# A change to a kernel

A Trainium2 kernel in raw Bass. Each change is traced through the code before it is run; then its result is given, and at the end why.

## The inputs

From the reference program:

~~~python
D_MODEL = 1024
BATCH = 1
SEQ = 256
DEPTH = 2
N_DENSE = (DEPTH + 1) // 2
N_MOE = DEPTH // 2
MLA_HEADS = 8
MLA_NOPE = 64
MLA_ROPE = 32
MLA_QK = MLA_NOPE + MLA_ROPE
MLA_V = 64
MLA_Q_RANK = D_MODEL // 4
MLA_KV_RANK = D_MODEL // 4
ROPE_BASE = 10000.0
Q_BLOCK = 128
GLA_HEADS = 4
GLA_DK = 64
GLA_DV = 128
GLA_GATE_RANK = 16
GLA_TAU = 16.0
GLA_CHUNK = 16
POOL_WINDOWS = (2, 4, 8, 16)
POOL_GROUP = 128
POOL_WIDTH = 4 * POOL_GROUP
N_BRANCH = 3
BRANCH_WIDTH = 512
D_FF = 2816
N_EXPERTS = 8
TOP_K = 2
D_EXPERT = 1408
EPS = 1e-6
IN_SPLITS = (MLA_Q_RANK, MLA_KV_RANK, MLA_ROPE,
             GLA_HEADS * GLA_DK, GLA_HEADS * GLA_DK, GLA_HEADS * GLA_DV, GLA_GATE_RANK, GLA_HEADS * GLA_DV,
             POOL_WIDTH, N_BRANCH * D_MODEL)
D_IN = sum(IN_SPLITS)
kernel_name = 'hybrid_mla_gla_pool_gated_moe'
_drawn_inputs = setup_inputs
def setup_inputs(seed: int = 0) -> dict:
    key = jax.random.key(seed)
    ks = jax.random.split(key, 32)
    f32 = jnp.float32
    def w(k, shape, fan_in):
        return jax.random.normal(k, shape, f32) * fan_in ** -0.5
    def gain(k, shape):
        return 1.0 + 0.05 * jax.random.normal(k, shape, f32)
    x = jax.random.normal(ks[0], (BATCH, SEQ, D_MODEL), f32)
    offset = jax.random.randint(ks[1], (BATCH, 1), 0, 1024, dtype=jnp.int32)
    positions = jnp.arange(SEQ, dtype=jnp.int32)[None, :] + offset
    return {
        'x': x,
        'positions': positions,
        'g_mix': gain(ks[2], (DEPTH, D_MODEL)),
        'w_in': w(ks[3], (DEPTH, D_MODEL, D_IN), D_MODEL),
        'g_cq': gain(ks[4], (DEPTH, MLA_Q_RANK)),
        'w_uq': w(ks[5], (DEPTH, MLA_Q_RANK, MLA_HEADS * MLA_QK), MLA_Q_RANK),
        'g_ckv': gain(ks[6], (DEPTH, MLA_KV_RANK)),
        'w_ukv': w(ks[7], (DEPTH, MLA_KV_RANK, MLA_HEADS * (MLA_NOPE + MLA_V)), MLA_KV_RANK),
        'g_qk_q': gain(ks[8], (DEPTH, MLA_QK)),
        'g_qk_k': gain(ks[9], (DEPTH, MLA_QK)),
        'w_gla_gate_up': w(ks[10], (DEPTH, GLA_GATE_RANK, GLA_HEADS * GLA_DK), GLA_GATE_RANK),
        'b_gla_gate': 0.1 * jax.random.normal(ks[11], (DEPTH, GLA_HEADS * GLA_DK), f32),
        'g_gla_out': gain(ks[12], (DEPTH, GLA_DV)),
        'w_pool': w(ks[13], (DEPTH, len(POOL_WINDOWS), POOL_GROUP, POOL_GROUP), POOL_GROUP),
        'pool_scale': gain(ks[14], (DEPTH, POOL_WIDTH)),
        'w_branch': w(ks[15], (DEPTH, N_BRANCH, BRANCH_WIDTH, D_MODEL), BRANCH_WIDTH),
        'w_out': w(ks[16], (DEPTH, D_MODEL, D_MODEL), D_MODEL),
        'g_ffn': gain(ks[17], (DEPTH, D_MODEL)),
        'w_ffn_gate': w(ks[18], (N_DENSE, D_MODEL, D_FF), D_MODEL),
        'w_ffn_up': w(ks[19], (N_DENSE, D_MODEL, D_FF), D_MODEL),
        'w_ffn_down': w(ks[20], (N_DENSE, D_FF, D_MODEL), D_FF),
        'w_router': w(ks[21], (N_MOE, D_MODEL, N_EXPERTS), D_MODEL),
        'w_exp_gate': w(ks[22], (N_MOE, N_EXPERTS, D_MODEL, D_EXPERT), D_MODEL),
        'w_exp_up': w(ks[23], (N_MOE, N_EXPERTS, D_MODEL, D_EXPERT), D_MODEL),
        'w_exp_down': w(ks[24], (N_MOE, N_EXPERTS, D_EXPERT, D_MODEL), D_EXPERT),
    }
def setup_inputs(seed=0):
    import zlib
    import numpy as np
    out = dict(_drawn_inputs(seed))
    spreads = {}
    factors = {'g_cq': 3.548, 'g_ckv': 2.795, 'g_qk_q': 4.46, 'g_qk_k': 4.525}
    for name, (base, spread) in spreads.items():
        noise = np.random.default_rng([zlib.crc32(name.encode()), seed]).standard_normal(out[name].shape)
        drawn = base * np.exp(spread * noise) if base else spread * noise
        out[name] = __import__('jax').numpy.asarray(drawn.astype(out[name].dtype))
    for name, factor in factors.items():
        out[name] = (out[name] * factor).astype(out[name].dtype)
    return out
~~~

## The kernel

This version passes the check below. Parts that the changes do not touch are left out, as marked.

~~~python
import concourse.bass as bass
from concourse import mybir
from contextlib import ExitStack
import numpy as np
D, T, DEPTH, P = 1024, 256, 2, 128
KD = D // P
TT = T // P
H, NOPE, ROPE, DV = 8, 64, 32, 64
QK = NOPE + ROPE
HALF = ROPE // 2
RANK = D // 4
KR = RANK // P
GH, GDK, GDV, GRANK, GC = 4, 64, 128, 16, 16
TAU = 16.0
LEVELS = 8
WINDOWS = (2, 4, 8, 16)
NG = len(WINDOWS)
NBR, BW = 3, 512
KB = BW // P
DFF, NE, DE = 2816, 8, 1408
EPS = 1e-6
ROPE_BASE = 10000.0
BIG = 1024.0
NEG = -1e30
C_Q, C_KV, C_KR = 0, RANK, 2 * RANK
C_GQ = C_KR + ROPE
C_GK = C_GQ + GH * GDK
C_GV = C_GK + GH * GDK
C_LR = C_GV + GH * GDV
C_OG = C_LR + GRANK
C_U = C_OG + GH * GDV
C_G = C_U + NG * P
UF = DE
FT = UF // P
GROUPS = [(0, 3), (3, 3), (6, 3), (9, 2)]
UNIT_LOADS = ["G0", "U0", "G1", "U1", "D0", "G2", "U2", "D1", "G3", "U3", "D2", "D3"]
NDENSE = DFF // UF
CAP = 96
PASSES = -(-T // CAP)
HALVES = 2 * len(UNIT_LOADS)
NSPLIT, ESPLIT = 3, 4
HALF_OF = {f"{c}{g}": 2 * UNIT_LOADS.index(f"{c}{g}") for c in "GUD" for g in range(len(GROUPS))}
# ... lines 43 to 49 stand in the diff
BATCH_AFTER = {j: k for k, j in enumerate((7, 8, 9, 10, 13, 14, 15, 16))}
TSLOTS = 5
LOGIT_BANKS = (6, 7)
EARLY, EARLY_PAIRS = 4, 3
LEAD_ZEROS = (3, 3, 2)
DB = 4
ROWS_DONE = NE + 1
def expert_after(e, j):
    what = list(EXPERT_AFTER.get(j, ()))
    if e == 0 and j == INFO_AFTER:
        what.append(("info", 0))
    if e in BATCH_IN and j in BATCH_AFTER:
        what.append(("gather", BATCH_AFTER[j]))
    return what
def rest_after(e, j):
    last = ("gu", len(GROUPS) - 1)
    late = ("gu", 0) if e == 0 else None
    what = [x for x in expert_after(e, j) if x not in (last, late)]
    what += [x for x in expert_after(e, j - 1) if x == late]
    return what + [x for x in expert_after(e, j + 1) if x == last]
def high_after(e, j):
    what = expert_after(e, j)
    return sorted(what, key=lambda x: x[0] == "gu") if e == 0 else what
def place_aux():
    where, count = {}, [0, 0]
    def take(key, bank):
        where[key] = (bank, count[bank])
        count[bank] += 1
    for e in range(NE):
        for j in range(HALVES):
            for what, x in expert_after(e, j):
                if what == "info":
                    take(("info", 0), 0)
                elif what == "tr":
                    take(("tr", e, x), x % 2)
                elif what == "gather":
                    for part in range(2):
                        take(("gather", BATCH_IN[e], x, part), part)
    return where, count
AUX, AUX_USES = place_aux()
def aux_use(r, *key):
    bank, n = AUX[key]
    return bank, AUX_USES[bank] * r + n
SLOT, NSLOT = 3072, 4
GB = P * max(n for _, n in GROUPS)
MB = 256
PIECES = 4
PARAMS = [("g_mix", DEPTH * KD), ("g_ffn", DEPTH * KD), ("g_cq", DEPTH * KR), ("g_ckv", DEPTH * KR),
          ("b_gla_gate", DEPTH * 2), ("g_gla_out", DEPTH), ("pool_scale", DEPTH * NG),
          ("g_qk_q", DEPTH), ("g_qk_k", DEPTH)]
PCOL, NPAR = {}, 0
for _n, _k in PARAMS:
    PCOL[_n] = NPAR
    NPAR += _k
LOADS = (["va", "vb", "cq", "ckv", "gq", "gk", "uq", "ukv", "oga", "ogb", "ua", "ub"]
         + [f"g{i}" for i in range(5)] + ["pool"] + [f"g{i}" for i in range(5, 12)]
         + ["br00", "br01", "br20", "br21", "br10", "br11"] + ["out0", "out2", "out1", "out3"])
NL = len(LOADS)
LAST_USE = {"uq": "q11", "ukv": "kv11", "pool": "pl1"}
W_IN = {"va": (C_GV, 256), "vb": (C_GV + 256, 272), "cq": (C_Q, 256), "ckv": (C_KV, 288), "gq": (C_GQ, 256), "gk": (C_GK, 256),
        "oga": (C_OG, 512), "ogb": (C_OG, 512), "ua": (C_U, 256), "ub": (C_U + 256, 256)}
GATE_LOADS = [f"g{i}" for i in range(12)]
BRANCH_LOADS = [f"br{n}{hf}" for n in (0, 2, 1) for hf in range(2)]
OUT_LOADS = [f"out{m}" for m in (0, 2, 1, 3)]
SPLIT = list(W_IN) + GATE_LOADS + BRANCH_LOADS + OUT_LOADS
SPLIT_NO = {name: i for i, name in enumerate(SPLIT)}
READER = {**{x: x for x in W_IN}, "ckv": "ckv1", "ogb": "og1", "vb": "vb1", **{x: f"b{x[2]}{x[3]}1" for x in BRANCH_LOADS},
          "out2": "w01", "out3": "w11"}
HALF_K = {"oga": 0, "ogb": 1}
PIECE_WORDS = {x: KD // (2 if x in HALF_K else 1) // PIECES * W_IN[x][1] if x in W_IN else 512 for x in SPLIT}
OPEN = ["oga"] + [f"g{i}" for i in range(0, 12, 2)] + ["out0", "out1"]
USED = [PIECES if x in OPEN else PIECES - 1 for x in SPLIT]
FIRST_ZEROS, MORE_ZEROS = 13, 5
assert len(UNIT_LOADS) % NSLOT == 0
def filled(segment, s):
    mixer, per = len(range(s, NL, NSLOT)), len(UNIT_LOADS) // NSLOT
    return [0, 0, mixer, NDENSE * per][segment]
def half_place(j):
    i = j // 2
    half = 0 if UNIT_LOADS[i][0] == "D" else j % 2
# ... lines 130 to 155 left out
def hybrid_trunk(nc, A, out):
# ... lines 157 to 161 left out
    with ctx:
# ... lines 163 to 168 left out
        def sem(name):
            if name not in sems:
                sems[name] = ctx.enter_context(nc.semaphore(name))
            return sems[name]
# ... lines 173 to 223 left out
        psel, _, pall = over(("psel", [P, TT, NE, CAP], F32R), ("qk_mid", [P, 512], F32), ("pall", [P, TT, NE, CAP], F32R))
# ... lines 225 to 266 left out
        def by_row(ap, n):
            return ap.unsqueeze(2).broadcast_to([P, TT, n])
        def every(ap, n):
            return ap.unsqueeze(1).broadcast_to([ap.shape[0], n, T])
# ... lines 271 to 279 left out
        slots = sb("slots", [P, CAP])
# ... lines 281 to 295 left out
        spare = sb("spare", [P, 2, TT, NE])
        rw = sb("rw", [P, NE])
# ... lines 298 to 344 left out
        def round_hi(act, u, j, kind, n):
# ... lines 346 to 349 left out
            if not isinstance(uses, int) or uses > 1:
# ... lines 351 to 371 left out
        def wait_aux_free(eng, b, n):
            if not isinstance(n, int) or n > 0:
# ... lines 374 to 398 left out
        def _(sp):
# ... lines 400 to 454 left out
            def unit_loads(kind, wg, wu, wd, x, uo):
                wg, wu, wd = wg[x], wu[x], wd[x]
                for i, name in enumerate(UNIT_LOADS):
# ... lines 458 to 462 left out
                    elif isinstance(uo, int) and uo == 0:
# ... lines 464 to 478 left out
            for i, name in enumerate(LOADS):
# ... lines 480 to 482 left out
                if i == 2:
# ... lines 484 to 486 left out
                    for x, g in enumerate(("g_qk_q", "g_qk_k")):
                        for L in range(DEPTH):
                            sp.dma_start(grope[:, x, L, :], A[g][L:L + 1, NOPE:QK].broadcast_to([P, ROPE]))\
# ... lines 490 to 509 left out
        def _(pe):
# ... lines 511 to 601 left out
            def zeros(n, b):
                for _ in range(n):
                    pe.matmul(PS[:, b, :], zb[:, :], zb[:, :].unsqueeze(1).broadcast_to([P, 4, P]), start=True, stop=True,
# ... lines 605 to 857 left out
            def dense(u, first=False):
# ... lines 859 to 871 left out
                for j in range(HALVES):
# ... lines 873 to 879 left out
                    if name[0] == "D":
                        if first and name == "D0" and j % 2 == 0:
# ... lines 882 to 886 left out
                            for b in range(4, 8):
                                pe.matmul(PS[:, b, :], zb[:, :], zb[:, :].unsqueeze(1).broadcast_to([P, 4, P]), start=True,
# ... lines 889 to 986 left out
            def row_info(r):
                b, uses = aux_use(r, "info", 0)
                pe.wait_ge(sem("pall_ready"), 2 * r + 2)
                pe.wait_ge(sem("wsel_ready"), 1)
                wait_aux_free(pe, b, uses)
                for e in range(NE):
                    for a in range(TT):
                        mm = pe.matmul(PS[0:CAP, 4 + b, RW * e:RW * (e + 1)], pall[:, a, e, :], wsel[:, a, e, :],
# ... lines 995 to 1005 left out
            def row_scales(r):
# ... lines 1007 to 1013 left out
                if isinstance(r, int):
# ... lines 1015 to 1017 left out
            def expert(r, e, n):
# ... lines 1019 to 1046 left out
                for j in range(HALVES):
# ... lines 1048 to 1053 left out
                    if name[0] == "D":
# ... lines 1055 to 1057 left out
                        if name == "D0" and j % 2 == 0 and not (isinstance(n, int) and n == 0):
                            pe.wait_ge(sem("first_ready"), n)
                            pe.wait_ge(sem("second_ready"), n)
                        if name == "D0" and j % 2 == 0 and isinstance(n, int) and n == 0:
# ... lines 1062 to 1072 left out
                    else:
                        up = name[0] == "U"
                        if j % 2 == 0 and not up and (g >= 2 or not (isinstance(n, int) and n == 0)):
# ... lines 1076 to 1090 left out
            def one_pass(r):
                n = r * NE
                if not isinstance(r, int):
                    pe.wait_ge(sem("first_ready"), n)
                    pe.wait_ge(sem("second_ready"), n)
                pe.wait_ge(sem("psel_ready"), 4 * r + 2)
                for pair in range(KD // 2):
                    early = isinstance(r, int) and pair < EARLY_PAIRS
# ... lines 1099 to 1108 left out
        def _(pool):
# ... lines 1110 to 1126 left out
            def select(t, pattern, base, cm, fill, op=ALU.is_ge):
                step(pool.affine_select(out=t, in_=t, compare_op=op, fill=fill, base=base, pattern=pattern,
                                        channel_multiplier=cm))
            select(maskc[:, 0:P], [[-1, P]], 0, 1, NEG)
            select(maskc[:, 2 * P:3 * P], [[-1, P]], 0, 1, NEG)
            for v in range(1, LEVELS - 1):
                r = 1 << (v - 1)
                x = qkd[:, 0, (v - 1) * 64:v * 64]
                x3 = x.rearrange("p (m r) -> p m r", r=r)
                select(x3, [[-2 * r, 64 // r], [0, r]], 0, 1, 0.0)
                select(x3, [[2 * r, 64 // r], [0, r]], r - 1, -1, 0.0)
                step(pool.tensor_copy(lower[:, v - 1, :].rearrange("p (n m) -> p n m", m=64),
                                      x.unsqueeze(1).broadcast_to([P, 4, 64])))
            pool.iota(cnt[:, :], pattern=[[1, PADW]], base=1, channel_multiplier=0).then_inc(sem("iotas"), 1)
            pool.iota(sloti[:, :], pattern=[[1, CAP]], base=0, channel_multiplier=0).then_inc(sem("iotas"), 1)
            pool.iota(toki[:, :], pattern=[[P, TT]], base=0, channel_multiplier=1).then_inc(sem("iotas"), 1)
            for L in range(DEPTH):
                for x in ("gq", "gk"):
                    _, _, free, n = use(L, x)
                    pool.wait_ge(free, n + 1)
                def decayed(v):
                    pool.wait_ge(sem("upper_exp"), level(L, v))
                    if v > 2:
                        _, f, _, n = use(L, f"v{v - 2}c1")
                        pool.wait_ge(f, n + 1)
                    x, w = halves(qkd[:, v % 2, :], v), halves(wexp[:, v % 2, :], v)
                    q_, k_ = (halves(y[:, :, :].rearrange("p d t -> p (d t)"), v) for y in (gq, gk))
                    if v > 1:
                        pool.wait_ge(sem("lower_exp"), (LEVELS - 1) * L + v - 1)
                        pool.tensor_tensor(x[:, :, 0, :], k_[:, :, 0, :], w[:, :, 0, :], MUL).then_inc(sem("keys_decayed"), 1)
                    pool.tensor_tensor(x[:, :, 1, :], q_[:, :, 1, :], w[:, :, 1, :], MUL).then_inc(sem("qkd_ready"), 1)
                decayed(1), decayed(2)
                for x in ("ua", "ub"):
                    _, _, free, n = use(L, x)
                    pool.wait_ge(free, n + 1)
                if L == 0:
                    pool.wait_ge(sem("windows"), 1)
                W = PADW + T
                step(pool.tensor_tensor(pwa[:, :, 1:W], u[:, :, 1:W], u[:, :, 0:W - 1], ADD))
                step(pool.tensor_tensor(pwb[:, 1:, 3:W], pwa[:, 1:, 3:W], pwa[:, 1:, 1:W - 2], ADD))
                step(pool.tensor_tensor(pwa[:, 2:, 7:W], pwb[:, 2:, 7:W], pwb[:, 2:, 3:W - 4], ADD))
                step(pool.tensor_tensor(pwb[:, 3, 15:W], pwa[:, 3, 15:W], pwa[:, 3, 7:W - 8], ADD))
                for g, w in enumerate(WINDOWS):
                    win = (pwa if g % 2 == 0 else pwb)[:, g, :]
                    step(pool.tensor_tensor(win[:, PADW:2 * PADW], win[:, PADW:2 * PADW], winf[:, g, :], MUL))
                    step(pool.tensor_scalar(win[:, PADW:W], win[:, PADW:W], 1.0 / w, None, MUL))
                    pool.tensor_tensor(u[:, g, PADW:W], win[:, PADW:W], u[:, g, PADW:W], SUB).then_inc(sem("pooled"), 1)
                _, f, _, n = use(L, "pt7")
                pool.wait_ge(f, n + 1)
                pool.memset(attn[:, :, :], 0.0).then_inc(sem("attn_clear"), 1)
                for v in range(3, LEVELS + 1):
                    decayed(v)
            _, f, _, n = use(DEPTH - 1, "pl1")
            pool.wait_ge(f, n + 1)
            step(pool.memset(tri, 1.0))
            pool.affine_select(out=tri, in_=tri, compare_op=ALU.is_ge, fill=0.0, base=-1, pattern=[[1, P]],
                               channel_multiplier=-1).then_inc(sem("tri_ready"), 1)
            y = out.rearrange("b (a p) d -> p (b a) d", p=P)
            for a in range(TT):
                for c in range(2):
                    _, _, free, n = use(DEPTH - 1, f"w{c}{a}")
                    pool.wait_ge(free, n + 1)
                pool.dma_start(y[:, a, :], x_tok[:, a, :]).then_inc(sem("residual_out"), 16)
            pool.wait_ge(sem("residual_out"), 16 * TT)
            def rows_added(r):
                pool.wait_ge(sem("rows_known"), r + 1)
                for e in range(NE):
                    n = r * NE + e
                    pool.wait_ge(sem("first_ready"), n + 1)
                    if e < NE - 1:
                        pool.wait_ge(sem("second_ready"), n + 1)
                    if r or e:
                        pool.wait_ge(sem("rows_added"), 16 * (ROWS_DONE * r + e))
                    if e < NE - 1:
                        pool.indirect_dma_start(out.rearrange("b t d -> (b t) d"), bass.IndirectOffsetOnAxis(row_of[0:CAP, e:e + 1], 0),
                                                ye[0:CAP, e % 2, :], None, compute_op=ADD).then_inc(sem("rows_added"), 16)
                        continue
                    for c in range(2):
                        if c:
                            pool.wait_ge(sem("second_ready"), n + 1)
# ... lines 1207 to 1219 stand in the diff
            act.dma_start(gain, A["g_mix"][0:1, :].broadcast_to([P, D])).then_inc(sem("gain_in"), 16)
            act.wait_ge(sem("rows_clear"), 1)
            for name, n in PARAMS:
                r0 = PCOL[name]
                wide = QK if name in ("g_qk_q", "g_qk_k") else P
                src = A[name] if wide == QK else A[name].rearrange("l (k p) -> (l k) p", p=P)
                act.dma_start(rows[r0:r0 + n, 0:wide], src).then_inc(sem("params_in"), 16)
            act.dma_start(wgu[:, :, :], A["w_gla_gate_up"].rearrange("l r c -> r l c")).then_inc(sem("gu_in"), 16)
            act.dma_start(wr[:, :, :], A["w_router"][0].rearrange("(k p) e -> p k e", p=P)).then_inc(sem("router_in"), 16)
            def full(L, name):
                bank, f, free, n = use(L, name)
                act.wait_ge(f, n + 1)
                return bank, free
            def freed(L, name):
                _, _, free, n = use(L, name)
                act.wait_ge(free, n + 1)
            def pcol(name, i=0, rows=P):
                return par[0:rows, PCOL[name] + i:PCOL[name] + i + 1]
            def two(ap):
                return ap.rearrange("p (a t) -> p a t", a=2)
            def split(L, name, pieces=range(PIECES)):
                s, r = slot_of(L, name)
                if (L, name) == (0, "va") and max(pieces) < PIECES // 2:
                    act.wait_ge(sem("va_first"), 16)
                else:
                    act.wait_ge(sem(f"slot_full{s}"), 16 * r)
                for p in pieces:
                    piece_done(act, L, name, p)
                    raw, hi, _ = piece_of(L, name, p)
                    act.activation(hi, raw, ACT.Copy).then_inc(sem("m_hi_ready"), 1)
            FIRST, LAST = range(PIECES - 1), [PIECES - 1]
            def load_gain(w):
                act.dma_start(gain, A[("g_mix", "g_ffn")[w % 2]][w // 2:w // 2 + 1, :].broadcast_to([P, D])).then_inc(sem("gain_in"), 16)
            def squared(w, a):
                if w == 0:
                    act.wait_ge(sem(f"x_in{a}"), 16)
                if a:
                    act.wait_ge(sem("squared"), 2 * w + 1)
                act.activation(squares, x_tok[:, a, :], ACT.Square, accum_out=ssn[:, a:a + 1]).then_inc(sem("squared"), 1)
            def roots(w):
                act.wait_ge(sem("squared"), 2 * w + 2)
                act.activation(inv_rms(w), ssn[:, :], ACT.Sqrt, bias=eps[:, 0:1], scale=1.0 / D).then_inc(sem("rn_ready"), 1)
            def high(w, a, c):
                bank, free = full(w // 2, f"{('hm', 'hf')[w % 2]}{a}{c}")
                x = bank.rearrange("p (k t) -> p k t", t=P)
                k = slice(4 * c, 4 * c + 4)
                if w == 2 * DEPTH - 1:
                    act.activation(hT[:, k, a * P:(a + 1) * P], x, ACT.Copy).then_inc(free, 1)
                else:
                    act.activation(h_hi[:, k, a * P:(a + 1) * P], x, ACT.Copy).then_inc(sem("h_hi_ready"), 1)
            def token_high(a, c):
                d = slice(c * 512, (c + 1) * 512)
                act.wait_ge(sem("xn_ready"), norm_block(2 * DEPTH - 1, a, c) + 1)
                act.activation(htok_hi[:, a, d], xn[:, a, d], ACT.Copy).then_inc(sem("htok_hi_ready"), 1)
            def spread(w):
                act.wait_ge(sem("rnb_full"), w + 1)
                act.activation(rnb[:, :], PS[:, 6, 0:T], ACT.Copy).then_inc(sem("rnb_set"), 1)
            def mixer(L):
                w = 2 * L
                if L:
                    split(L, "va")
                    high(w, 0, 0), high(w, 0, 1)
                else:
                    high(w, 0, 0), split(L, "va", [0]), high(w, 0, 1), split(L, "va", [1]), split(L, "va", [2, 3])
                high(w, 1, 0), high(w, 1, 1)
                split(L, "vb")
                if L == 0:
                    bank, free = full(-1, "par")
                    act.activation(par[:, :], bank[:, 0:NPAR], ACT.Copy).then_inc(free, 1)
                    freed(-1, "par")
                    c = PCOL["g_qk_q"]
                    act.activation(par[NOPE:QK, c:c + 2 * DEPTH], ones[NOPE:QK, 0:2 * DEPTH], ACT.Copy).then_inc(sem("gains_ready"), 1)
                squared(w, 0), squared(w, 1), roots(w)
                split(L, "cq", FIRST)
                spread(w)
                split(L, "cq", LAST)
                split(L, "ckv", FIRST)
                act.wait_ge(sem("rn_set"), w + 1)
                bank, _ = full(L, "cq")
                for a in range(TT):
# ... lines 1300 to 1521 left out
            def rows_out(r, e, n):
                if e == 0:
                    act.wait_ge(sem("rows_known"), r + 1)
                if e > 1:
                    act.wait_ge(sem("rows_added"), 16 * (ROWS_DONE * r + e - 1))
                elif not isinstance(r, int):
                    act.wait_ge(sem("rows_added"), 16 * ROWS_DONE * r)
# ... lines 1529 to 1533 left out
            def expert(r, e, n):
                for j in range(HALVES + 1):
                    if j == ESPLIT - 1 and e > 0:
                        rows_out(r, e - 1, n - 1)
                    for what, g in high_after(e, j - ESPLIT):
                        if what == "gu":
# ... lines 1540 to 1543 left out
                            if g >= 2 or not (isinstance(n, int) and n == 0):
# ... lines 1545 to 1556 left out
                    if j < HALVES and not (j < EARLY and isinstance(n, int) and n == 0):
                        round_hi(act, expert_unit(n), j, 1, n)
            def one_pass(r):
# ... lines 1560 to 1562 left out
                if isinstance(r, int):
# ... lines 1564 to 1582 left out
        def _(dve):
# ... lines 1584 to 1595 left out
            def tables():
# ... lines 1597 to 1605 left out
                step(dve.tensor_tensor(ang[:, 0, :].rearrange("p (a j) -> p a j", a=TT), posf.unsqueeze(2).broadcast_to([P, TT, HALF]),
                                       invf[:, :].unsqueeze(1).broadcast_to([P, TT, HALF]), MUL))
# ... lines 1608 to 1623 left out
                step(dve.tensor_copy(slots[:, :], sloti[:, :]))
                step(dve.tensor_scalar(slots[:, :], slots[:, :], BIG, None, ADD))
                step(dve.tensor_copy(iot8[:, :], sloti[:, 0:NE]))
                step(dve.tensor_copy(tokf[:, :], toki[:, :]))
                token = tokf[:, :].unsqueeze(2).broadcast_to([P, TT, NE])
                dve.tensor_copy(wsel[:, :, :, 2], token)
                dve.tensor_scalar(wsel[:, :, :, 3], token, 0.0, None, MUL)
            def rope_factors():
# ... lines 1632 to 1634 left out
                for L in range(DEPTH):
                    for x in range(2):
                        g = grope[:, x, L, :].rearrange("p (s j) -> p s j", s=2)
                        by_cos, by_sin = (ropes[:, L, x, i, :, :].rearrange("p a (s j) -> p a s j", s=2) for i in range(2))
                        for s in range(2):
                            gs, other = (g[:, i, :].unsqueeze(1).broadcast_to([P, TT, HALF]) for i in (s, 1 - s))
# ... lines 1641 to 1643 left out
            def latent_inverse(L):
# ... lines 1645 to 1647 left out
                dve.tensor_tensor(two_rl, two_rl, inv_rms(2 * L).unsqueeze(1).broadcast_to([P, 2, TT]), MUL)\
# ... lines 1649 to 1697 left out
            def mixer(L):
# ... lines 1699 to 1764 left out
                by_cos, by_sin = (ropes[:, L, 0, i, :, :].unsqueeze(2).broadcast_to([P, TT, H, ROPE]) for i in range(2))
# ... lines 1766 to 1770 left out
                dve.tensor_tensor(rk16.rearrange("p (a h) -> p a h", a=TT), rk16.rearrange("p (a h) -> p a h", a=TT),
                                  sskr.unsqueeze(2).broadcast_to([P, TT, H]), ADD).then_inc(sem("k_sums"), 1)
# ... lines 1773 to 1777 left out
                for x in QUADS:
                    a, hf = int(x[0]), int(x[1])
                    bank, free = full(L, f"kv{x}")
                    rk = rk16[:, a * H + 4 * hf:a * H + 4 * hf + 4].unsqueeze(2).broadcast_to([P, 4, NOPE])
                    dve.tensor_tensor(kt_[:, a, 4 * hf:4 * hf + 4, 0:NOPE],
                                      bank.rearrange("p (h c) -> p h c", h=4)[:, :, 0:NOPE], rk, MUL).then_inc(free, 1)
                for a in range(TT):
                    rk = rk16[:, a * H:(a + 1) * H].unsqueeze(2).broadcast_to([P, H, ROPE])
                    ins = dve.tensor_tensor(kt_[:, a, :, NOPE:QK], krt[:, 0, a, :].unsqueeze(1).broadcast_to([P, H, ROPE]), rk, MUL)
# ... lines 1787 to 1803 left out
                def longer(v):
                    dve.wait_ge(sem("upper_exp"), level(L, v))
                    x = halves(cum[:, :, :].rearrange("p d t -> p (d t)"), v)
                    ends = x[:, :, 0, -1:].broadcast_to([P, T >> (v - 1), 1 << (v - 1)])
                    dve.tensor_tensor(x[:, :, 1, :], x[:, :, 1, :], ends, ADD).then_inc(sem("cum_ready"), 1)
                    dve.wait_ge(sem("cum_ready"), level(L, v + 1))
                def to_end(v):
# ... lines 1811 to 1813 left out
                    ends = x[:, :, 0, -1:].broadcast_to([P, T >> (v - 1), 1 << (v - 1)])
# ... lines 1815 to 1821 left out
                if L == 0:
# ... lines 1823 to 1825 left out
                    dve.tensor_tensor(wr[:, :, :], wr[:, :, :], par[:, c:c + KD].unsqueeze(2).broadcast_to([P, KD, NE]), MUL)\
# ... lines 1827 to 1859 left out
                def near(v):
                    if v == 0:
                        dve.wait_ge(sem("attn_clear"), L + 1)
                    for c in range(2):
# ... lines 1864 to 1866 left out
                        if v == 0:
                            ins = dve.copy_predicated(attn[:, c, :].rearrange("p (n t) -> p n t", t=P),
                                                      ident[:, :].bitcast(I32).unsqueeze(1).broadcast_to([P, 4, P]),
# ... lines 1870 to 2004 left out
                    chosen(0)
                    rest_half(dve, (L, 0), 1, 0)
                x_plus(1, 1)
                gained(w + 1, 1, 1)
                if L == DEPTH - 1:
                    placed(0), selected(0, *BATCHES[0])
                    rest_half(dve, (L, 0), 1, 1)
                if L < DEPTH - 1:
                    low(w + 1, 0, 1)
                    rest_lo(dve, (L, 0), 1)
                    low(w + 1, 1, 1)
                    rest_lo(dve, (L, 0), 2)
                    inverse(w + 1), diagonal(w + 1)
                else:
                    chosen(1), placed(1), selected(1, *BATCHES[0])
                    token_low(1, 1)
            def dense(u, first=False):
                def gate_up(g):
                    g0, gn = GROUPS[g]
                    if first and g == 0:
                        dve.wait_ge(sem("rnb_set"), 2)
                    def gate_scaled(t):
                        if t < gn - 1:
                            dve.wait_ge(sem("tile_full"), (FT - len(GROUPS)) * u + sum(x[1] - 1 for x in GROUPS[:g]) + t + 1)
                        else:
                            wait_used(dve, dense_unit(u), HALF_OF[f"U{g}"] + 1)
                        dve.tensor_tensor(sil[:, t, :], PS[:, tile_bank(g0 + t), 0:T], rnb[:, :], MUL).then_inc(sem("gate_scaled"), 1)
                    def hidden(t):
                        dve.wait_ge(sem("sil_ready"), FT * u + g0 + t + 1)
                        dve.tensor_tensor(hidf[:, t, :], sil[:, t, :], PS[:, tile_bank(g0 + t), T:2 * T], MUL)\
                           .then_inc(sem("hidf_ready"), 1)
                    gate_scaled(0)
                    if g > 0 or not first:
                        dve.wait_ge(sem("hid_hi_ready"), len(GROUPS) * u + g)
                    for t in range(1, gn):
                        gate_scaled(t), hidden(t - 1)
                    hidden(gn - 1)
                    dve.wait_ge(sem("hid_hi_ready"), len(GROUPS) * u + g + 1)
                    dve.tensor_tensor(hid_lo[:, g0:g0 + gn, :], hidf[:, 0:gn, :], hid_hi[:, g0:g0 + gn, :].bitcast(F32), SUB)\
                       .then_inc(sem("hid_lo_ready"), 1)
                for j in range(HALVES):
                    for _, g in DENSE_AFTER.get(j - NSPLIT, ()):
                        gate_up(g)
                    if not (first and j < NSPLIT):
                        rest_lo(dve, dense_unit(u), j)
            def chosen(a):
                dve.wait_ge(sem("logits_full"), a + 1)
                lg = PS[:, LOGIT_BANKS[a], 0:NE]
                step(dve.max(rt8[:, a, :], lg))
                step(dve.max_index(ri8[:, a, :], rt8[:, a, :], lg))
                step(dve.tensor_copy(rf8[:, a, 0:2], ri8[:, a, 0:2]))
                step(dve.tensor_tensor(m12[:, a, :, :], iot8[:, :].unsqueeze(1).broadcast_to([P, 2, NE]),
                                       rf8[:, a, 0:2].unsqueeze(2).broadcast_to([P, 2, NE]), ALU.is_equal))
                dve.tensor_tensor(msel[:, a, :], m12[:, a, 0, :], m12[:, a, 1, :], ADD).then_inc(sem("msel_ready"), 1)
                dve.wait_ge(sem("msel_ready"), a + 1)
            def placed(a):
                dve.wait_ge(sem("rank_full"), a + 1)
                step(dve.scalar_tensor_tensor(pos[:, a, :], msel[:, a, :], BIG, PS[:, LOGIT_BANKS[0], (a + 1) * NE:(a + 2) * NE],
                                              MUL, ADD))
            def selected(a, e0, ne):
                dve.tensor_tensor(psel[:, a, e0:e0 + ne], slots[:, :].unsqueeze(1).broadcast_to([P, ne, CAP]),
                                  pos[:, a, e0:e0 + ne].unsqueeze(2).broadcast_to([P, ne, CAP]), ALU.is_equal)\
                   .then_inc(sem("psel_ready"), 1)
            mixer(0)
            dense(0, first=True)
            with dve.Fori(1, NDENSE) as i:
                dense(i)
            mixer(1)
            def tokens(r, batch, k):
                e0, ne = BATCHES[batch]
                b, uses = aux_use(r, "gather", batch, k, 1)
                wait_aux_full(dve, b, uses)
                s0 = e0 % TSLOTS
                dve.tensor_copy(hTe[:, s0:s0 + ne, 1, k:k + 1, :],
                                PS[:, 4 + b, 0:ne * CAP].rearrange("p (k e c) -> p e k c", k=1, e=ne))\
                   .then_inc(sem(f"aux_free{b}"), 1)
            def first_tokens(r, pair):
                e0, ne = BATCHES[0]
                dve.wait_ge(sem("first_lo_full"), KD // 2 * r + pair + 1)
                dve.tensor_copy(hTe[:, 0:ne, 1, 2 * pair:2 * pair + 2, :],
# ... lines 2085 to 2090 stand in the diff
                    dve.wait_ge(sem("rows_added"), 16 * ROWS_DONE * r)
                wait_used(dve, expert_unit(n), HALVES - 1)
                dve.tensor_scalar(ye[0:CAP, e % 2, 512:1024], PS[0:CAP, 7, :], rw[0:CAP, e:e + 1], None, MUL)\
                   .then_inc(sem("second_ready"), 1)
            def row_info(r):
                b, uses = aux_use(r, "info", 0)
                wait_aux_full(dve, b, uses)
                if not isinstance(r, int):
                    dve.wait_ge(sem("rows_added"), 16 * ROWS_DONE * r)
                info = PS[0:CAP, 4 + b, 0:RW * NE].rearrange("p (e s) -> p e s", s=RW)
                dve.tensor_reduce(rw[0:CAP, :], info[:, :, 0:2], AX.X, ADD)
                dve.tensor_copy(row_of[0:CAP, :], info[:, :, 2])
                for c in range(2):
                    dve.tensor_scalar(half_row[0:CAP, c:c + 1], info[:, NE - 1, 2:3], 2.0, float(c), MUL, ADD)\
                       .then_inc(sem(f"aux_free{b}") if c else sem("rows_known"), 1)
            def expert(r, e, n):
                for j in range(HALVES + 1):
                    if j == ESPLIT - 1 and e > 0:
                        rows_out(r, e - 1, n - 1)
                    if j == HALF_OF["U0"] + ESPLIT and e == 0:
# ... lines 2111 to 2116 stand in the diff
                            dve.wait_ge(sem("sile_ready"), len(GROUPS) * n + g + 1)
                            dve.tensor_tensor(hide[:, g % 2, 0:gn * P], sile[:, g % 2, 0:gn * P],
                                              PS[0:CAP, 2 * (g % 2) + 1, 0:gn * P], MUL).then_inc(sem("hide_ready"), 1)
                        elif what == "tr":
                            g0, gn = GROUPS[g]
                            b, _ = aux_use(r, "tr", e, g)
                            dve.wait_ge(sem("hdT_hi_ready"), len(GROUPS) * n + g + 1)
                            dve.tensor_tensor(hdT_lo[:, g0:g0 + gn, :],
                                              PS[:, 4 + b, 0:gn * CAP].rearrange("p (k c) -> p k c", k=gn),
                                              hdT_hi[:, g0:g0 + gn, :].bitcast(F32), SUB).then_inc(sem(f"aux_free{b}"), 1)
                        elif what == "info":
                            row_info(r)
                        elif what == "gather":
                            tokens(r, BATCH_IN[e], g)
                    if j < HALVES and not (j < EARLY and isinstance(n, int) and n == 0):
                        rest_lo(dve, expert_unit(n), j)
            def scales(r):
                dve.wait_ge(sem("rsl_full"), r + 1)
                dve.tensor_reduce(rsl[0:CAP, :], PS[0:CAP, 6, 0:2 * NE].rearrange("p (e s) -> p e s", s=2), AX.X, ADD)\
                   .then_inc(sem("rsl_ready"), 1)
                if isinstance(r, int):
                    dve.wait_ge(sem("totals_full"), 1)
                    dve.tensor_tensor(spare[:, 0, :, :], PS[:, LOGIT_BANKS[1], NE:2 * NE].unsqueeze(1).broadcast_to([P, TT, NE]),
                                      tokf[:, :].unsqueeze(2).broadcast_to([P, TT, NE]), ADD)
                    dve.tensor_reduce(rsm[:, 8:9], PS[:, LOGIT_BANKS[1], NE:2 * NE], AX.X, MAX)\
                       .then_inc(sem("totals_read"), 1)
            def most_rows():
                step(dve.tensor_tensor(rsm[:, 0:2], rt8[:, :, 1], rt8[:, :, 0], SUB))
                inverse(2 * DEPTH - 1)
                dve.tensor_tensor(rsm[:, 0:2], rsm[:, 0:2], inv_rms(2 * DEPTH - 1), MUL).then_inc(sem("logit_gap"), 1)
# ... lines 2147 to 2153 stand in the diff
                    step(dve.reciprocal(rsm[:, 4:6], rsm[:, 4:6]))
                    step(dve.tensor_tensor(rsm[:, 6:8], rsm[:, 2:4], rsm[:, 4:6], MUL))
                    pairs = rsm[:, 4:8].rearrange("p (j a) -> p j a", j=2)
                    step(dve.tensor_tensor(pairs, pairs, inv_rms(2 * DEPTH - 1).unsqueeze(1).broadcast_to([P, 2, TT]), MUL))
                    for a in range(TT):
                        step(dve.tensor_scalar(wt[:, a, :], m12[:, a, 1, :], rsm[:, 6 + a:7 + a], None, MUL))
                        step(dve.scalar_tensor_tensor(wt[:, a, :], m12[:, a, 0, :], rsm[:, 4 + a:5 + a], wt[:, a, :], MUL, ADD))
                    step(dve.tensor_copy(wsel[:, :, :, 0], wt[:, :, :]))
                    dve.tensor_tensor(wsel[:, :, :, 1], wt[:, :, :], wsel[:, :, :, 0].bitcast(F32), SUB).then_inc(sem("wsel_ready"), 1)
                    dve.wait_ge(sem("totals_read"), 1)
                    step(dve.tensor_scalar(rsm[:, 9:10], rsm[:, 8:9], float(CAP), 1.0, ALU.is_gt, ADD))
# ... lines 2165 to 2170 stand in the diff
                    step(dve.scalar_tensor_tensor(every_pos, pos[:, :, :], float(CAP), free, ADD, SUB))
                else:
# ... lines 2173 to 2182 stand in the diff
                if not isinstance(r, int):
                    for a in range(TT):
                        selected(a, e0, ne)
                for pair in range(KD // 2):
                    first_tokens(r, pair)
                if isinstance(r, int):
                    for j in range(2, EARLY):
                        rest_lo(dve, (1, 0), j)
                    most_rows()
                for a in range(TT):
                    selected(a, e0 + ne, NE - ne)
                dve.wait_ge(sem("psel_ready"), 4 * r + 4)
                dve.tensor_scalar(pos[:, :, :], pos[:, :, :], float(CAP), None, SUB).then_inc(sem("pos_step"), 1)
                dve.wait_ge(sem("pos_step"), r + 1)
                for e in range(NE):
                    expert(r, e, n + e)
                rows_out(r, NE - 1, n + NE - 1)
            one_pass(0)
            dve.wait_ge(sem("passes_known"), 1)
            npass = dve.value_load(npi[0:1, 0:1], min_val=1, max_val=PASSES)
            with dve.If(npass > 1):
                with dve.Fori(1, npass) as r:
                    one_pass(r)
class Chain:
    def __init__(self, eng, sem):
        self.eng, self.sem, self.n = eng, sem, 0
    def __call__(self, ins):
        ins.then_inc(self.sem, 1)
        self.n += 1
        self.wait()
    def wait(self):
        self.eng.wait_ge(self.sem, self.n)
_INS = ["x", "positions", "g_mix", "w_in", "g_cq", "w_uq", "g_ckv", "w_ukv", "g_qk_q", "g_qk_k", "w_gla_gate_up",
        "b_gla_gate", "g_gla_out", "w_pool", "pool_scale", "w_branch", "w_out", "g_ffn", "w_ffn_gate", "w_ffn_up",
        "w_ffn_down", "w_router", "w_exp_gate", "w_exp_up", "w_exp_down"]
def kernel(**inputs):
    import numpy as _np
    import concourse.bacc as _bacc
    from concourse import mybir as _mybir
    from concourse.bass_utils import run_bass_kernel_spmd as _run
    nc = _bacc.Bacc("TRN2", target_bir_lowering=False, num_devices=1)
    arrays, aps = {}, {}
    for name in _INS:
        a = _np.ascontiguousarray(inputs[name])
        arrays[f"in_{name}_dram"] = a
        aps[name] = nc.dram_tensor(f"in_{name}_dram", a.shape, _mybir.dt.from_np(a.dtype), kind="ExternalInput").ap()
    out = nc.dram_tensor("out_dram", (1, T, D), _mybir.dt.float32, kind="ExternalOutput").ap()
    hybrid_trunk(nc, aps, out)
    r = _run(nc, [arrays], core_ids=[0])
    return r.results[0]["out_dram"]
~~~

## The check

Each version is built for the chip and then run in the instruction-level simulator with its race detector on. The run must end, and the outputs must be finite and agree with the reference within bounds. A version can fail by a data race, a semaphore race, a deadlock, NaN or inf, wrong values, a read of memory that it has not written, or a refusal by the build. The simulator fills memory that was never written with NaN and refuses most reads of bytes that still belong to an earlier tile.

## Change 1, to the kernel above

~~~diff
--- before.py
+++ after.py
@@ -43,7 +43,8 @@
 DENSE_AFTER = {HALF_OF[f"U{g}"] + 1: [("gu", g)] for g in range(4)}
 EXPERT_AFTER = {3: [("gu", 0)], 6: [("tr", 0)], 7: [("gu", 1)], 11: [("tr", 1)], 13: [("gu", 2)],
                 17: [("tr", 2)], 19: [("gu", 3)], 20: [("tr", 3)]}
-INFO_AFTER = 15
+INFO_AFTER = 20
+EVERY_AT, FIRST_ROWS_AT = 15, 17
 RW = 4
 BATCHES = [(0, 2), (2, 3), (5, 3)]
 BATCH_IN = {1: 1, 3: 2}
@@ -1207,13 +1208,14 @@
                         pool.indirect_dma_start(out.rearrange("b t (c d) -> (b t c) d", c=2), bass.IndirectOffsetOnAxis(half_row[0:CAP, c:c + 1], 0),
                                                 ye[0:CAP, e % 2, c * 512:(c + 1) * 512], None, compute_op=ADD)\
                             .then_inc(sem("rows_added"), 16)
-                pool.wait_ge(sem("rows_added"), 16 * ROWS_DONE * (r + 1))
-            rows_added(0)
             pool.wait_ge(sem("passes_known"), 1)
             npass = pool.value_load(npi[0:1, 0:1], min_val=1, max_val=PASSES)
+            rows_added(0)
             for r in range(1, PASSES):
                 with pool.If(npass > r):
                     rows_added(r)
+                    pool.wait_ge(sem("rows_added"), 16 * ROWS_DONE * (r + 1))
+            pool.wait_ge(sem("rows_added"), 16 * ROWS_DONE)
         @block.scalar
         def _(act):
             rows = ring[:, NSLOT - 1, 0:P]
@@ -2085,6 +2087,8 @@
                                 PS[:, 2 * pair + 1, 0:2 * ne * CAP].rearrange("p (k e c) -> p e k c", k=2, e=ne))\
                    .then_inc(sem("first_lo_copied"), 1)
             def rows_out(r, e, n):
+                if e == 0:
+                    dve.wait_ge(sem("rows_known"), r + 1)
                 if e > 1:
                     dve.wait_ge(sem("rows_added"), 16 * (ROWS_DONE * r + e - 1))
                 elif not isinstance(r, int):
@@ -2111,6 +2115,10 @@
                         scales(r)
                     if j == HALF_OF["G2"] + ESPLIT and e == 0:
                         weigh(r)
+                    if j == EVERY_AT and e == 0:
+                        every_place(r)
+                    if j in (FIRST_ROWS_AT, FIRST_ROWS_AT + 2) and e == 0:
+                        all_rows((j - FIRST_ROWS_AT) // 2)
                     for what, g in rest_after(e, j - ESPLIT):
                         if what == "gu":
                             g0, gn = GROUPS[g]
@@ -2147,7 +2155,6 @@
                 dve.wait_ge(sem("rsp_ready"), 1)
                 dve.tensor_tensor(rsp[:, :, 1], inv_rms(2 * DEPTH - 1), rsp[:, :, 0].bitcast(F32), SUB).then_inc(sem("rsp_ready"), 1)
             def weigh(r):
-                free, every_pos = spare[:, 0, :, :], spare[:, 1, :, :]
                 if isinstance(r, int):
                     dve.wait_ge(sem("top_exp"), 1)
                     step(dve.tensor_scalar(rsm[:, 4:6], rsm[:, 2:4], 1.0, None, ADD))
@@ -2165,6 +2172,9 @@
                     for x in range(2, PASSES):
                         step(dve.scalar_tensor_tensor(rsm[:, 9:10], rsm[:, 8:9], float(x * CAP), rsm[:, 9:10], ALU.is_gt, ADD))
                     dve.tensor_copy(npi[:, :], rsm[:, 9:10]).then_inc(sem("passes_known"), 1)
+            def every_place(r):
+                free, every_pos = spare[:, 0, :, :], spare[:, 1, :, :]
+                if isinstance(r, int):
                     step(dve.scalar_tensor_tensor(free, pos[:, :, :], -2.0, free, MUL, ADD))
                     step(dve.tensor_scalar(free, free, BIG - 2.0 * CAP, None, ADD))
                     step(dve.scalar_tensor_tensor(free, msel[:, :, :], -1.0, free, ADD, MUL))
@@ -2173,10 +2183,11 @@
                     step(dve.tensor_scalar(every_pos, every_pos, float(CAP), None, SUB))
                     step(dve.tensor_scalar(free, every_pos, BIG, float(T), ALU.is_lt, MUL))
                     step(dve.tensor_tensor(every_pos, every_pos, free, ADD))
-                for a in range(TT):
-                    dve.tensor_tensor(pall[:, a, :, :], slots[:, :].unsqueeze(1).broadcast_to([P, NE, CAP]),
-                                      every_pos[:, a, :].unsqueeze(2).broadcast_to([P, NE, CAP]), ALU.is_equal)\
-                       .then_inc(sem("pall_ready"), 1)
+            def all_rows(a):
+                every_pos = spare[:, 1, :, :]
+                dve.tensor_tensor(pall[:, a, :, :], slots[:, :].unsqueeze(1).broadcast_to([P, NE, CAP]),
+                                  every_pos[:, a, :].unsqueeze(2).broadcast_to([P, NE, CAP]), ALU.is_equal)\
+                   .then_inc(sem("pall_ready"), 1)
             def one_pass(r):
                 n = r * NE
                 e0, ne = BATCHES[0]
~~~

### Trace

1. The diff, in order.
 - `INFO_AFTER` goes from 15 to 20. `EVERY_AT = 15` and `FIRST_ROWS_AT = 17` are new. This touches `AUX` placement, PSUM banks 4 and 5, and `aux_full`/`aux_free`.
 - Pool: the `passes_known` wait and the `npi` load move ahead of `rows_added(0)`. The closing wait leaves `rows_added`; it stands inside each `If`, and as `16 * ROWS_DONE` at the end.
 - Vector `rows_out`: `rows_known >= r + 1` is added when e is 0.
 - Vector `expert`: calls to `every_place` at j 15 and `all_rows` at j 17 and 19, for e 0.
 - `weigh` is cut in three. The `spare` arithmetic becomes `every_place` and the `pall` writes become `all_rows(a)`.

2. Aux placement. For e = 0, `expert_after` gives tr0 at 6, tr1 at 11, tr2 at 17, and tr3 then info at 20. `place_aux` takes bank 0 for tr0 (n 0), tr2 (n 1) and info (n 2), and bank 1 for tr1 (n 0) and tr3 (n 1). Earlier, info had n 1 and tr2 n 2. The table is rebuilt from the same function, and the total per bank is unchanged. The next bank 0 use in expert 1 is n 3 either way.

3. Does every engine reach j = 20 for info? Vector loops over `range(HALVES + 1)`, 0 to 24, with `rest_after(e, j - ESPLIT)`. At j = 24 the argument is 20, the last trip. `rest_after(0, 20)` removes only gu0 and gu3, leaving tr3 then info. Scalar's `high_after(0, 20)` sorts stably and keeps tr3 before info. The PE call site is left out; tr3 sits at 20 already, so that trip is served there.

4. Vector order in expert 0. `HALF_OF["U0"]` is 2, so `scales` is at 6. G2 is entry 5, half 10, so `weigh` is at 14. Then come `every_place` at 15, `all_rows(0)` at 17, `all_rows(1)` at 19 and `row_info` at 24. None is in a skipped branch.

5. Inputs of `every_place`. It reads `free`, which `scales` wrote from bank 7 totals plus `tokf`. `scales` ends with `totals_read`, on a later Vector instruction, and `weigh` does `dve.wait_ge(sem("totals_read"), 1)` at j 14. The wait stays in `weigh`, before j 15 on the same queue. `pos` was last changed before the expert loop, closed by `pos_step >= r + 1`. `msel` was closed by `msel_ready`. Nothing printed between 14 and 15 writes either. The separate wait on `npi` is not needed here, as `every_place` does not read it.

6. Do names and branches survive the cut? `free` and `every_pos` are bound in `every_place`, and `every_pos` again in `all_rows`. What remains of `weigh` uses neither. The `else` now pairs with the new `if isinstance(r, int)`, so later passes run the subtract, compare and add steps as before. `weigh(r)` in a dynamic pass issues nothing, and the chain step count in the loop body is unchanged.

7. Is `every_pos` complete before `all_rows` reads it? In pass 0 the branch's last operation is wrapped in `step`, which waits on its increment. Both readers follow it.

8. `pall` bytes. `psel` and `pall` come from one `over(...)` call whose body is left out. If they coincided, writes at j 14 would already have destroyed the selections gathered in experts 1 and 3, and writes at j 17 and 19 still precede those gathers. The relation is not altered. The reader waits `pall_ready >= 2 * r + 2`; each `all_rows` adds one, so pass 0 gives 2. In pass 1 the rewrite at j 17 comes after Vector's pass 0 `row_info` waited for the PE product, so the old reads are over.

9. Could PE's wait for `pall_ready` form a cycle? PE stands at its info point after half 20, needing Vector trips 17 and 19. At those trips Vector handles `rest_after` arguments 13 and 15 and the low parts of halves 17 and 19, all upstream of half 20. `all_rows(1)` comes before the low part of half 19, which the product needs anyway. PE also needs bank 0 free after tr2; Vector frees it at j 21, and trips 20 to 23 need nothing after info (gu3 is at trip 22, argument 18, before the info point). No cycle follows.

10. `row_info` on Vector at trip 24 first handles tr3 in bank 5, waiting for Scalar's fourth `hdT_hi_ready`, then waits for bank 4 full. PE has issued tr3 and info by then. PE's wait for `wsel_ready` was met at j 14.

11. Readers of row info. Vector's `rows_out(r, 0)` runs at expert 1, j 3, three trips after `row_info`. Is `rw` complete? The new wait takes `rows_known`, incremented by the first `half_row` write, behind the `rw` reduce on Vector's strict FIFO. Vector increments it earlier in its own stream, so it cannot block itself. Scalar also waits `rows_known` at e 0. It is then past expert 0 and owes the info product nothing. Pool waits `rows_known >= r + 1` before using `row_of`. The later `half_row` c = 1 is read only at e 7, after `second_ready`.

12. Pool, pass 0. It waits `passes_known >= 1`, raised in `weigh(0)`, which needs no expert scatter. The earlier wait `residual_out >= 16 * TT` remains. `npi` is read after its writer's increment and written once. Scatters wait 16e for e 1 to 7, then two half-row transfers raise 112 to 128 and 144.

13. Removed closing wait. With one pass, the final wait of 144 catches both halves; no intermediate count is tested while both are in flight. With two passes, `rows_added(1)` at e 0 waits `16 * (9 * 1 + 0)` = 144 before accumulating, so no accumulate overlaps another on the same rows. The wait in its `If` is 288. For r = 2 the start asks 288 and the end 432. The final 144 is then already exceeded.

14. Reuse of `rw`, `row_of` and `half_row` in later passes: Vector's `row_info` waits `16 * ROWS_DONE * r`, so every pass r - 1 scatter has landed. `ye` at e 0 and 1 waits the same value on both engines.

15. Legality. No operand shape or memory changed; the moved operations are identical Vector instructions. No tile was added, so space is untouched. The new `rows_known` wait takes `r + 1`, a form already used by Scalar in the dynamic loop.

16. Weighing. The riskiest access is PE's later read of `pall`, now written at j 17 and 19, closed by `pe.wait_ge(sem("pall_ready"), 2 * r + 2)`. Next is Vector's read of `rw`, closed by the new `rows_known` wait. The remaining doubt is in unseen PE lines that might depend on info's place. The forecast is that the run ends with correct values.

Verdict before the run: it passes the check (chance of passing: 88 in 100).

### Result

The version passed the check. It also gave the right result on a Trainium2 chip.

## Why change 1 passed

A near version failed with a data race:

~~~text
RaceCondition: Single-core race (core 0)
READ(rw) without proper synchronization with prior op WRITE(rw) which is DVE instruction #901, but this READ is only synchronized with DVE instructions through #900.
Prior Instruction I-17347 : DVE TensorReduce wait:S[aux_full0]>=3 out=[dt.float32@rw_set:[[8, 96], [1, 8]]] in=[dt.float32@PS_set+2048:[[4096, 96], [4, 8], [1, 2]]] op=AluOpType.add axis=AxisListType.X 
[cut]
~~~

From that version to this one:

~~~diff
--- before.py
+++ after.py
@@ -2088,4 +2088,6 @@
                    .then_inc(sem("first_lo_copied"), 1)
             def rows_out(r, e, n):
+                if e == 0:
+                    dve.wait_ge(sem("rows_known"), r + 1)
                 if e > 1:
                     dve.wait_ge(sem("rows_added"), 16 * (ROWS_DONE * r + e - 1))
~~~

The most fragile access is Vector reading `rw[0:CAP, e:e + 1]` in `rows_out`. With `INFO_AFTER = 20`, `row_info` runs on Vector's trip 24, the last of expert 0. The first `rows_out` comes at `j == ESPLIT - 1` of expert 1. Bank 0 now serves tr0, tr2 and then info, so no later use of that bank in expert 0 waits for info's `aux_free0`.

The line that holds is `dve.wait_ge(sem("rows_known"), r + 1)`. The first `half_row` write increments that semaphore after the `rw` reduce, on a strict FIFO engine.

The near version lacks only this wait. Its message names the write as a DVE TensorReduce waiting `aux_full0` >= 3, which is info as the third use of bank 0. The read of `rw` was synchronized only through #900, and the reduce is #901. `wait_used(dve, expert_unit(n), HALVES - 1)` covers expert 0's matmuls, not this reduce.

In the kernel before the change, info was use 1 of bank 0 and tr2 use 2, counted from 0. Likely tr2's wait for info's `aux_free0`, then Vector's wait on `hdT_hi_ready` for group 2, carried the ordering; the PE lines are left out.

The deciding rule is the race detector's, as the message puts it: a Vector READ after a Vector WRITE of the same bytes has to be synchronized with that write. The Trainium skill's VectorE page says that the DRAIN does not make a same-engine read after write safe, and a semaphore does. The message enforces the same rule.

The trace in hindsight. The forecast was right. Step 11 decided it: it asked whether `rw` is complete and closed the question with `rows_known`, the wait whose absence the near version's run reports. One count there is false: "three trips after `row_info`". From trip 24 of expert 0 to j 3 of expert 1 is four trips, with j 0, 1 and 2 between. Step 2's use numbers recount correctly, and info as n 2 agrees with the message's wait for 3. Steps 3 and 9 rested on a PE call site that is left out. The pass settles that doubt for pass 0. Whether the test's inputs need a second pass is not shown, so steps 13 and 14 stay argued from the code.

To carry over. When a producer moves later on the same Vector queue, list the later waits that used to cover its completion by way of another engine. Check that its reader still has one, since queue order does not make a same-engine read after write safe.
